# A change to a kernel

A Trainium2 kernel in Tile. Each change is traced through the code before it is run; then its result is given, and at the end why.

## The inputs

From the reference program:

~~~python
D_MODEL = 2048
BATCH = 1
SEQ = 256
DEPTH = 1
RWKV_HEAD_DIM = 64
RWKV_HEADS = (D_MODEL // 2) // RWKV_HEAD_DIM
RWKV_DIM = RWKV_HEADS * RWKV_HEAD_DIM
DECAY_LORA = 64
ICLR_LORA = 64
GATE_LORA = 160
ATTN_HEAD_DIM = 64
ATTN_Q_HEADS = (D_MODEL // 2) // ATTN_HEAD_DIM
ATTN_KV_HEADS = max(1, ATTN_Q_HEADS // 8)
ATTN_GROUP = ATTN_Q_HEADS // ATTN_KV_HEADS
WINDOW = 128
FFN_DIM = 4 * D_MODEL
NORM_EPS = 1e-6
RWKV_GN_EPS = 64e-5
N_BRANCHES = 2
RWKV_COLS = 3 * RWKV_DIM + DECAY_LORA + ICLR_LORA + GATE_LORA
ATTN_Q_COLS = ATTN_Q_HEADS * ATTN_HEAD_DIM
ATTN_KV_COLS = ATTN_KV_HEADS * ATTN_HEAD_DIM
ATTN_COLS = ATTN_Q_COLS + 2 * ATTN_KV_COLS
GATE_COLS = N_BRANCHES * D_MODEL
IN_COLS = RWKV_COLS + ATTN_COLS + GATE_COLS
kernel_name = "hybrid_rwkv7_swa_sink_alibi_block"
_first_inputs = setup_inputs
~~~

The reference program's inputs, by name, type and shape:

~~~text
x: float32 [1, 256, 2048]
c: float32 [1, 2048]
w_ada: float32 [1, 2048, 12288]
b_ada: float32 [1, 12288]
norm1_gain: float32 [1, 2048]
w_in: float32 [1, 2048, 8736]
b_in: float32 [1, 8736]
rwkv_mix: float32 [1, 3360]
rwkv_w0: float32 [1, 1024]
rwkv_w2: float32 [1, 64, 1024]
rwkv_a0: float32 [1, 1024]
rwkv_a2: float32 [1, 64, 1024]
rwkv_g2: float32 [1, 160, 1024]
rwkv_k_k: float32 [1, 1024]
rwkv_k_a: float32 [1, 1024]
rwkv_r_k: float32 [1, 16, 64]
rwkv_ln_w: float32 [1, 1024]
rwkv_ln_b: float32 [1, 1024]
attn_sinks: float32 [1, 16]
w_branch_rwkv: float32 [1, 1024, 2048]
w_branch_attn: float32 [1, 1024, 2048]
w_out: float32 [1, 2048, 2048]
norm2_gain: float32 [1, 2048]
w_up: float32 [1, 2048, 8192]
w_down: float32 [1, 8192, 2048]
final_gain: float32 [2048]
~~~

## The kernel

This version passes the check below. Parts that the changes do not touch are left out, as marked.

~~~python
import math
from contextlib import ExitStack
import numpy as np
import concourse.bass as bass
import concourse.tile as tile
from concourse import mybir
from concourse._compat import with_exitstack
F32 = mybir.dt.float32
F32R = mybir.dt.float32r
I32 = mybir.dt.int32
AF = mybir.ActivationFunctionType
ALU = mybir.AluOpType
AX = mybir.AxisListType
PSUM = bass.MemoryType.PSUM
P = 128
T = 256
D = 2048
KC = D // P
C = 1024
FFN = 4 * D
HQ = 16
WIN = 128
# ... lines 23 to 48 stand in the diff
KAPPA = -math.exp(-0.5)
O_R, O_K, O_V, O_WD, O_GD = 0, 1024, 2048, 3072, 3200
O_Q, O_AK, O_GR, O_GA = 3360, 4384, 4640, 6688
K_ID, K_ON, K_BO, K_MT, K_B2, K_LV, K_DI, K_RS, K_I16 = 0, 128, 256, 384, 512, 514, 578, 962, 1222
# ... lines 53 to 80 left out
def hybrid_block(ctx: ExitStack, tc, x, c, w_ada, b_ada, norm1_gain, w_in, b_in, rwkv_mix, rwkv_w0,
# ... lines 82 to 85 left out
    V, S, G, TE = nc.vector, nc.scalar, nc.gpsimd, nc.tensor
    const = ctx.enter_context(tc.tile_pool(name="const", bufs=1))
    wp = ctx.enter_context(tc.tile_pool(name="wp", bufs=2))
    hp = ctx.enter_context(tc.tile_pool(name="hp", bufs=1))
    mm = ctx.enter_context(tc.tile_pool(name="mm", bufs=NMM, space=PSUM))
    ax = ctx.enter_context(tc.tile_pool(name="ax", bufs=8 - NMM, space=PSUM))
    uid = [0]
    def nm(s):
        uid[0] += 1
        return f"{s}_{uid[0]}"
    def ps_mm():
        return mm.tile([P, 512], F32, tag="mm", name=nm("mm"))
    def ps_ax():
        return ax.tile([P, 512], F32, tag="ax", name=nm("ax"))
    kt = const.tile([P, K_I16], F32, name="kt")
    nc.sync.dma_start(kt[:, 0:2 * P], consts[:, 0:2 * P])
    ident = kt[:, K_ID:K_ID + P]
# ... lines 103 to 106 left out
    colC = const.tile([P, 112], F32, name="colC")
    cact = const.tile([P, KC], F32, name="cact")
    omm = const.tile([P, 27], F32, name="omm")
    bom = const.tile([P, 27], F32, name="bom")
    sc1 = const.tile([P, KC], F32, name="sc1")
    sh1 = const.tile([P, KC], F32, name="sh1")
    sc2 = const.tile([P, KC], F32, name="sc2")
    sh2 = const.tile([P, KC], F32, name="sh2")
    gtc = const.tile([P, 2 * KC], F32, name="gtc")
    kam = const.tile([P, 8], F32, name="kam")
    sinkb = const.tile([P, HQ], F32, name="sinkb")
    A_BR, A_BL, A_BQ, A_BK, A_BG, A_MX, A_ML, A_G1, A_C = 0, 24, 27, 35, 37, 69, 93, 96, 112
    B_W0, B_A0, B_KK, B_KA, B_RK, B_LW, B_LB, B_G2 = 0, 8, 16, 24, 32, 40, 48, 56
    mx_ctx = ExitStack()
# ... lines 121 to 129 stand in the diff
    rowB = tl("bt", (P,), 2)
    rowC = tl("kt", (P,), 2)
    rowc = tl("vt", (P,), 2)
    G.memset(rowA[:], 0.0)
    cpad = tl("in", (KC, 32), 2)
    G.memset(cpad[:], 0.0)
# ... lines 136 to 145 stand in the diff
    G.dma_start(rowA[26:27, 0:32], b_in[3328:3360].rearrange("(a b) -> a b", a=1))
    rows(rowA, A_BQ, b_in[O_Q:O_Q + 42 * P], 42)
    rows(rowA, A_MX, rwkv_mix[0:3328], 26)
    G.dma_start(rowA[95:96, 0:32], rwkv_mix[3328:3360].rearrange("(a b) -> a b", a=1))
    for r0, src, n in ((B_W0, rwkv_w0, 8), (B_A0, rwkv_a0, 8), (B_KK, rwkv_k_k, 8),
                       (B_KA, rwkv_k_a, 8), (B_RK, rwkv_r_k, 8), (B_LW, rwkv_ln_w, 8),
                       (B_LB, rwkv_ln_b, 8), (B_G2, norm2_gain, 16)):
        rows(rowB, r0, src, n)
    G.dma_start(sinkb[:], attn_sinks.rearrange("(a b) -> a b", a=1).broadcast_to([P, HQ]))
    pc = ps_ax()
    TE.transpose(pc[:, 0:KC], rowc[0:KC, :], kt[0:KC, K_ID:K_ID + KC])
    S.activation(cact[:], pc[:, 0:KC], AF.Tanh, scale=0.5)
    V.tensor_scalar(cact[:], cact[:], 1.0, 0.5, op0=ALU.add, op1=ALU.mult)
    V.tensor_tensor(cact[:], cact[:], pc[:, 0:KC], op=ALU.mult)
    V.tensor_copy(cpad[:, :, 0], cact[:])
    def ada_sum(acc, n, dst, c0, seg, gain):
        ps = ps_ax()
        for j in range(n):
            TE.matmul(ps[:, j:j + 1], lhsT=acc[:, j * P:(j + 1) * P], rhs=ones[:, 0:1], start=True, stop=True)
        o = dst[:, c0:c0 + n]
# ... lines 166 to 199 stand in the diff
    def rows_of(dst, wide, cols):
        V.tensor_copy(wide[:], cols.unsqueeze(2).broadcast_to([P, KC, P]))
        for j in range(4):
            ps = ps_ax()
            for i in range(4):
                TE.matmul(ps[:, i * P:(i + 1) * P], lhsT=wide[:, 4 * j + i, :], rhs=ident, start=True, stop=True)
            S.copy(dst[:, j * 512:(j + 1) * 512], ps[:])
    bg, att, rw = [], [], []
    rate = {"bg": 0.0, "att": 0.0, "rw": 0.0}
    owed = {"bg": 0.0, "att": 0.0, "rw": 0.0}
# ... lines 210 to 222 left out
    def finish(queue):
        while queue:
            advance(queue)
    def split(nk, width, load):
        step = max(1, 1024 // width)
        for a in range(0, nk, step):
            m = min(step, nk - a)
            raw = wp.tile([P, m, width], F32, tag="raw", bufs=RAWB, name=nm("raw"))
            load(raw, a, m)
            hi = wp.tile([P, m, width], F32R, tag="whi", bufs=4, name=nm("whi"))
            lo = wp.tile([P, m, width], F32R, tag="wlo", bufs=4, name=nm("wlo"))
# ... lines 234 to 240 stand in the diff
            for c0, n in cols:
                nc.sync.dma_start(raw[:, :, o:o + n],
                                  w.rearrange("(kc p) n -> p kc n", p=P)[:, k0 + a:k0 + a + m, c0:c0 + n])
                o += n
        for a, n, hi, lo in split(nk, width, load):
            for wt, xs in ((hi, (xh, xl)), (lo, (xh,))):
                for kk in range(n):
                    k = k0 + a + kk
# ... lines 249 to 255 stand in the diff
            pulse(0.5)
    def cols_product(w, kblocks, c0, widths, xh, xl):
        ps = ps_mm()
        for k0 in range(0, kblocks, 8):
            feed(w, k0, 8, [(c0, sum(widths))], [(ps, j, m) for j, m in enumerate(widths)], xh, xl, 0, kblocks - 1)
        return ps
    def rows_product(w, kb0, kblocks, c0, uh, ul, apart=False):
        pss = [ps_mm(), ps_ax()]
        wv = w.rearrange("(kc p) n -> p kc n", p=P)
        def part(tb, ks, pairs):
# ... lines 266 to 273 left out
        for a, n, hi, lo in split(kblocks, 512, load):
            ks = range(a, a + n)
# ... lines 276 to 284 left out
        for ks, pairs in late:
# ... lines 286 to 289 left out
    xn_ = [tl("ar", (4, T), 2) for _ in range(2)] + [tl(n, (2, T), 2) for n in ("vt", "bt") for _ in range(2)]
# ... lines 291 to 293 left out
    def rsqrt(y, x_, t, steps=3):
        V.tensor_scalar(t.bitcast(I32), x_.bitcast(I32), 1, None, op0=ALU.arith_shift_right)
        V.tensor_scalar(y.bitcast(I32), t.bitcast(I32), -1, 0x5f3759df, op0=ALU.mult, op1=ALU.add)
        for _ in range(steps):
# ... lines 298 to 326 stand in the diff
        ps = ps_ax()
        for i in range(2):
            for tb in range(2):
                k = 2 * k2 + i
                TE.transpose(ps[:, i * T + tb * P:i * T + (tb + 1) * P], xt[tb][:, k * P:(k + 1) * P], ident)
        S.copy(xnT(2 * k2, 2), ps[:])
    def halves(what):
        ts = [[hp.tile([P, 8, T], F32R, tag=f"{n}{i}", name=nm(what)) for i in range(2)] for n in ("hA", "hB")]
        return [(lambda k, t=t: t[k // 8][:, k % 8, :]) for t in ts]
    hA, hB = halves("h")
    def flat(t, g=0):
        return t[:, 2 * g:2 * g + 2, :].rearrange("p a b -> p (a b)")
# ... lines 339 to 345 stand in the diff
           [(("q", i), O_Q + 256 * i) for i in range(1, 4)] + \
           [((n, ss), o + 256 * ss) for ss in range(2, 2 + NKEY) for n, o in (("k", O_K), ("r", O_R), ("v", O_V))] + \
           [(("g", g), O_GR + 256 * g) for g in range(NSUM)]
    t_s1 = tl("p4", (4, T), 2)
    t_s2 = tl("p4", (4, T), 2)
    rest = [(t, i) for t in [tl("tt", (8, T), 2) for _ in range(2)] for i in range(4)]
    rest = [(t_s1, 0), (t_s1, 1), (t_s2, 0), (t_s2, 1)] + rest
    def shifted(dst, ps, m, j):
        mix, om = colA[0:m, A_MX + j:A_MX + j + 1], omm[0:m, j:j + 1]
        S.activation(dst[:, 1:T], ps[:, 1:T], AF.Identity, bias=colA[0:m, j:j + 1], scale=om)
        S.activation(dst[:, 0:1], ps[:, 0:1], AF.Identity, bias=bom[0:m, j:j + 1], scale=om)
        V.scalar_tensor_tensor(dst[:, 1:T], in0=ps[:, 0:T - 1], scalar=mix, in1=dst[:, 1:T],
# ... lines 358 to 364 stand in the diff
        for i in range(2):
            for t in sbd[j][i]:
                G.memset(t[:], 0.0)
    def c4(t):
        return t.rearrange("p (c t) -> p c t", c=NCH)
    def chunk(c):
        return slice(c * L, (c + 1) * L)
    def zipped(gens):
        gens = list(gens)
        while gens:
# ... lines 375 to 381 left out
    yr, spilled = {}, set()
    A_RKV = (("k", 8), ("r", 0), ("v", 16))
    def prep(ss, st):
# ... lines 385 to 389 left out
        for i in range(2):
# ... lines 391 to 393 left out
            aT, eN, kk = [p4[:, o * T:(o + 1) * T] for o in range(3)]
# ... lines 395 to 401 left out
            p1 = ps_ax()
# ... lines 403 to 450 left out
            while "sums" not in spilled:
                print("wait sums")
# ... lines 453 to 456 left out
            for h in range(2):
                pT = ps_ax()
                for c in range(NCH):
                    cp, p = c // 2, c % 2
                    a2 = ar[HS[h], i, c].rearrange("p a b -> p (a b)")
# ... lines 462 to 474 left out
            for n, (src, dst) in enumerate(((bn[:], "bt"), (ke, "kt"), (vT, "vt"))):
# ... lines 476 to 478 left out
                for cp in range(2):
                    TE.transpose(pbn[:, o + cp * P:o + (cp + 1) * P], src[:, cp * P:(cp + 1) * P], ident)
                S.copy(tok[dst][:, i].rearrange("p a b -> p (a b)"), pbn[:, o:o + T])
            yield
    BP = 16 * L + 16
    MP = 4 * BP
    scr = tc.dram_tile([2 * 2 * 8, MP], F32, name="scr")
    scr2 = tc.dram_tile([2, 2 * 2 * 8, MP], F32, name="scr2")
    def square(t):
        return t[:, 0:L * L].rearrange("u (s t) -> u s t", t=L)
# ... lines 489 to 499 stand in the diff
        x16 = tl("p4", (2, 16, 16), 2)
        tmp = tl("rs", (L,), 4)
        nc.sync.dma_start(x16[:, 0].rearrange("p a b -> p (a b)"), consts[:, K_I16:K_I16 + 256])
        yield
        for s in range(15):
            n, m = 15 - s, s + 1
            t_ = tmp[:, 0:n * m].rearrange("p (n m) -> p n m", m=m)
            G.tensor_tensor(t_, a16[:, s, m:16].unsqueeze(2).broadcast_to([P, n, m]),
                            x16[:, 0, s:s + 1, 0:m].broadcast_to([P, n, m]), op=ALU.mult)
            G.tensor_tensor(x16[:, 0, m:16, 0:m], x16[:, 0, m:16, 0:m], t_, op=ALU.add)
# ... lines 510 to 518 left out
        for _ in range(WAIT16):
# ... lines 520 to 557 left out
    def chain(j, st, dd):
# ... lines 559 to 561 left out
        for c in range(NCH):
# ... lines 563 to 586 left out
            for i in range(2):
# ... lines 588 to 606 left out
                for h in range(2):
                    o = slice(320 + h * L, 320 + (h + 1) * L)
                    u = 4 * i + 2 * h + cp
                    TE.matmul(pR[R, o], lhsT=tt[R, u, 1, L:P], rhs=vt[R, i, cp, chunk(h)], start=(h == 0),
                              stop=False, skip_group_check=True)
                    TE.matmul(pR[R, o], lhsT=tt[R, u, 0, L:P], rhs=rs[R, 1, chunk(h)], start=False,
                              stop=(c == 0), skip_group_check=True)
                if c:
                    TE.matmul(pR[R, 320:320 + P], lhsT=ar[:, i, c, 1, :], rhs=Sm[:], start=False,
                              stop=True, skip_group_check=True)
# ... lines 617 to 622 stand in the diff
            bs = tl("bs", (NCH, 6), 2)
            mv = tl("mv", (NCH, 2), 2)
            for c in range(NCH):
# ... lines 626 to 628 left out
            V.tensor_scalar(rd[:, 4:8], mv[:, :, 1], GN_EPS, None, op0=ALU.add)
# ... lines 630 to 633 left out
            for c in range(NCH):
                yc = y[:, i, chunk(c)]
                if N_ACT:
                    S.activation(yc, yc, AF.Identity, bias=rd[:, 4 + c:5 + c], scale=rd[:, c:c + 1])
                else:
                    V.tensor_scalar(yc, yc, mv[:, c, 0:1], rd[:, c:c + 1], op0=ALU.subtract, op1=ALU.mult)
            lg = tl("lg", (2, P), 2)
            cl = slice(b * P, (b + 1) * P)
            nc.sync.dma_start(lg[:, 0, :], rwkv_g2[0:P, cl])
            nc.sync.dma_start(lg[0:32, 1, :], rwkv_g2[P:P + 32, cl])
            yield
            pF = ps_ax()
# ... lines 646 to 652 stand in the diff
            V.tensor_tensor(yo[:], yo[:], st["bv"][:, i, :], op=ALU.add)
            V.tensor_tensor(yo[:], yo[:], pF[:, T:], op=ALU.mult)
            if ss < 2:
                nc.sync.dma_start(yrd[b], yo[:])
            else:
                split_y(b, yo[:])
            yield
    def split_y(b, yo):
        S.copy(yr["hi"][:, b, :], yo)
        V.tensor_tensor(yr["lo"][:, b, :], yo, yr["hi"][:, b, :].bitcast(F32), op=ALU.subtract)
    def rwkv(in0, in1):
# ... lines 664 to 670 stand in the diff
                for j in range(2):
                    for n in range(3):
                        nc.sync.dma_start(inp[j][:, n].rearrange("p a b -> p (a b)"), rkvd[3 * j + n])
            sts = [{"in": inp[j]} for j in range(2)]
            yield from zipped(last)
            yield from zipped(prep(ss + j, sts[j]) for j in range(2))
            dds = [tl("in", (12, 2, L), 2) for _ in range(2)]
            yield from inverse16(dds)
            yield from zipped(levels(sts[j], dds[j]) for j in range(2))
            yield from zipped(chain(j, sts[j], dds[j]) for j in range(2))
            last = [norm(ss + j, sts[j]) for j in range(2)]
        yr["hi"] = tl("tt", (8, T), 2, F32R)
        yr["lo"] = tl("tt", (8, T), 2, F32R)
        y0 = tl("ar", (4, T), 2)
        nc.sync.dma_start(y0[:], yrd[:].rearrange("b p t -> p b t"))
        for b in range(4):
# ... lines 687 to 699 stand in the diff
            TE.matmul(ps[:, 0:P], lhsT=qT[hs, 0:P], rhs=kd[hs, kv, 0:P], start=True, stop=True)
            TE.matmul(ps[:, P:W3], lhsT=qT[hs, P:T], rhs=kd[hs, kv, :], start=True, stop=True)
            V.scalar_tensor_tensor(sT[:, hh, :], in0=kt[:, K_DI:K_DI + W3],
                                   scalar=-(2.0 ** (-(2 * qb + hh + 1) / 2.0)), in1=ps[:, 0:W3],
                                   op0=ALU.mult, op1=ALU.add)
        yield
        V.tensor_reduce(m[:, 0:2], sT[:, :, 0:P], axis=AX.X, op=ALU.max)
        V.tensor_reduce(m[:, 2:4], sT[:, :, P:W3], axis=AX.X, op=ALU.max)
        sk = sinkb[:, 2 * qb:2 * qb + 2].rearrange("p (o h) -> p o h", o=1).broadcast_to([P, 2, 2])
        def m2(i):
            return m[:, 4 * i:4 * i + 4].rearrange("p (o h) -> p o h", o=2)
        V.tensor_tensor(m2(0), m2(0), sk, op=ALU.max)
        V.tensor_scalar(m[:, 4:8], m[:, 0:4], -1.0, None, op0=ALU.mult)
        V.tensor_tensor(m2(2), sk, m2(0), op=ALU.subtract)
        S.activation(m[:, 8:12], m[:, 8:12], AF.Exp)
        for n in range(2):
            for hh in range(2):
                o = sT[:, hh, 0:P] if n == 0 else sT[:, hh, P:W3]
                i = 2 * n + hh
                S.activation(o, o, AF.Exp, bias=m[:, 4 + i:5 + i], scale=1.0, accum_out=m[:, 12 + i:13 + i])
        V.tensor_tensor(m[:, 12:16], m[:, 12:16], m[:, 8:12], op=ALU.add)
        V.reciprocal(m[:, 16:20], m[:, 12:16])
        for n in range(2):
            for hh in range(2):
                o = sT[:, hh, 0:P] if n == 0 else sT[:, hh, P:W3]
                i = 16 + 2 * n + hh
# ... lines 726 to 732 stand in the diff
                TE.transpose(pt[:, kb * P:(kb + 1) * P], sT[:, hh, kb * P:(kb + 1) * P], ident)
            pT = pTs[:, hh, :]
            S.copy(pT, pt[:, 0:W3])
        if ASPLIT:
            yield
        for hh in range(2):
            pT = pTs[:, hh, :]
            hs = slice(hh * L, (hh + 1) * L)
            vs = slice(kv * L, (kv + 1) * L)
            TE.matmul(po[hs, 0:P], lhsT=vtok[:, 0, vs], rhs=pT[:, 0:P], start=True, stop=True)
# ... lines 743 to 756 stand in the diff
                yield from g
        else:
            yield from zipped(two)
    def begin_heads():
        shifted(tw, e_l[:, 0:T], P, 24)
        S.activation(tw[0:L, :], tw[0:L, :], AF.Tanh)
        shifted(sgd, e_l[:, T:2 * T], P, 25)
        S.activation(sgd[:], sgd[:], AF.Tanh, scale=0.5)
        V.tensor_scalar(sgd[:], sgd[:], 1.0, 0.5, op0=ALU.add, op1=ALU.mult)
        in0, in1 = [tl("in", (3, 2, T), 2) for _ in range(2)]
        for n, ((_, a_b), e) in enumerate(zip(A_RKV, (e_k, e_r, e_v))):
            for i in range(2):
                shifted(in0[:, n, i, :], e[:, i * T:(i + 1) * T], P, a_b + i)
        for n, (_, a_b) in enumerate(A_RKV):
            t, o = rest[n]
            for i in range(2):
                shifted(in1[:, n, i, :], t[:, 2 * o + i, :], P, a_b + 2 + i)
# ... lines 774 to 784 stand in the diff
            for hh in range(2):
                G.tensor_copy(kd[HS[hh], kv, :], kvf[HS[kv], 0, :])
        ps = ps_ax()
        for kb in range(2):
            TE.transpose(ps[:, kb * P:(kb + 1) * P], kvf[:, 1, kb * P:(kb + 1) * P], ident)
        S.copy(vtok[:].rearrange("p a b -> p (a b)"), ps[:, 0:2 * P])
        for q2 in range(4):
            att.append(pair(q2, q0 if q2 == 0 else None))
    drain(first)
    nc.sync.dma_start(kt[:, 2 * P:], consts[:, 2 * P:K_I16])
    for row, colt, n in ((rowA, colA, P), (rowB, colB, 72)):
        pa = ps_ax()
        TE.transpose(pa[:, 0:n], row[0:n, :], kt[0:n, K_ID:K_ID + n])
# ... lines 798 to 800 left out
    V.tensor_scalar(colB[:, B_W0:B_W0 + 16], colB[:, B_W0:B_W0 + 16], 0.5, None, op0=ALU.mult)
    V.tensor_scalar(colB[:, B_KA:B_KA + 8], colB[:, B_KA:B_KA + 8], 0.5, None, op0=ALU.mult)
    V.tensor_scalar(kam[:], colB[:, B_KA:B_KA + 8], -1.0, 1.0, op0=ALU.mult, op1=ALU.add)
# ... lines 804 to 813 stand in the diff
        for i in range(2):
# ... lines 815 to 833 stand in the diff
                if part == 0:
# ... lines 835 to 841 stand in the diff
                    elif what == "g":
                        gate_out(n, t, o)
                    elif what == "q":
                        for j in range(2):
                            S.activation(t[:, j, :], t[:, j, :], AF.Identity, bias=q8[:, 2 * n + j:2 * n + j + 1],
                                         scale=0.125)
                        nc.sync.dma_start(qd[n], o)
            if part == 3 and g2 == 2:
                finish(bg)
                begin_heads()
                begin_attention()
                rate["rw"], rate["att"] = RATE_RW, RATE_ATT
        finish(bg)
    bg.append(ada_vec(2, gtc[:, 0:KC]))
    bg.append(ada_vec(4, sc2, colB[:, B_G2:B_G2 + KC]))
    bg.append(ada_vec(3, sh2))
    mad = tc.dram_tile([8, P, 2 * T], F32, name="mad")
    def gates(g):
        ps = cols_product(w_in, KC, O_GR + g * 256, [P, P], hA, hB)
        gate_out(g, tl("gr", (2, T), 3), ps)
# ... lines 862 to 897 stand in the diff
    rate["bg"] = RATE_BG2
    print("rw left", len(rw))
    finish(rw)
    mhi, mlo = halves("m")
    yh, yl = [(lambda k, t=t: t[:, k, :]) for t in (yr["hi"], yr["lo"])]
# ... lines 903 to 909 stand in the diff
        V.scalar_tensor_tensor(o, in0=o, scalar=1.0, in1=ps[:], op0=ALU.add, op1=ALU.mult)
        V.tensor_tensor(o, o, flat(ma), op=ALU.add)
        for i in range(2):
            k = 2 * g + i
            S.copy(mhi(k), t[:, i, :])
            V.tensor_tensor(mlo(k), t[:, i, :], mhi(k).bitcast(F32), op=ALU.subtract)
    mx_ctx.close()
    ml = ctx.enter_context(tc.tile_pool(name="ml", bufs=1, reuse_waits="tile"))
# ... lines 918 to 952 stand in the diff
    for tb in range(2):
        TE.matmul(ps[:, tb * P:(tb + 1) * P], lhsT=rb[:, tb, :], rhs=ident, start=True, stop=True)
# ... lines 955 to 977 stand in the diff
        return u
    def down(g, u):
        for cg in range(4):
            cs_ = slice(cg * 512, (cg + 1) * 512)
            last = g == NG - 1
            if last:
                for tb in range(2):
                    o = acc[:, tb, cs_]
                    V.tensor_tensor(o, o, gt2[:, cs_], op=ALU.mult)
                    V.tensor_tensor(o, o, x1[:, tb, cs_], op=ALU.add)
            pss = rows_product(w_down, g * 8, 8, cg * 512, *[(lambda k, a=a: u[:, a, k, :]) for a in range(2)],
                               apart=(last and cg == 3))
            for tb in range(2):
                o = acc[:, tb, cs_]
                if g == 0:
                    S.copy(o, pss[tb][:])
                elif not last:
                    V.tensor_tensor(o, o, pss[tb][:], op=ALU.add)
                else:
                    t = ml.tile([P, 512], F32, tag="tt", bufs=2, name=nm("tt"))
# ... lines 998 to 1016 stand in the diff
        if g == NG - 2:
            finish(bg)
            wide = ml.tile([P, KC, P], F32, tag="fg", name="wide2")
            gt2 = ml.tile([P, D], F32, tag="gt", name="gt2")
            rows_of(gt2, wide, gtc[:, KC:])
            fg = ml.tile([P, D], F32, tag="fg", name="fg")
            nc.sync.dma_start(fg[:], final_gain.rearrange("(a b) -> a b", a=1).broadcast_to([P, D]))
# ... lines 1024 to 1029 left out
def kernel(**inputs):
# ... lines 1031 to 1034 left out
    for name in _INS:
# ... lines 1036 to 1042 left out
        args.append(nc.dram_tensor(f"in_{name}_dram", a.shape, mybir.dt.from_np(a.dtype), kind="ExternalInput").ap())
    k = _constants()
    arrays["consts_dram"] = k
    args.append(nc.dram_tensor("consts_dram", k.shape, F32, kind="ExternalInput").ap())
    args.append(nc.dram_tensor("out_0_dram", (T, D), F32, kind="ExternalOutput").ap())
# ... lines 1048 to 1051 left out
~~~

## The check

Each version is built for the chip and then run in the instruction-level simulator with its race detector on. The run must end, and the outputs must be finite and agree with the reference within bounds. A version can fail by a data race, a semaphore race, a deadlock, NaN or inf, wrong values, a read of memory that it has not written, or a refusal by the build. The simulator fills memory that was never written with NaN and refuses most reads of bytes that still belong to an earlier tile. Tile gives a tile its slot at its first write; tiles of one tag take their slots in the order in which the code first writes them, while other ready work may be reordered; a deadlock over slots is found when the kernel is built. The race detector takes semaphore waits and drains, with what follows from them, as order. Queue order serves between TensorE's matmuls and transposes, except in the row-tile case below; on another engine it does not order a compute instruction's write after an earlier compute instruction's read, whatever the distance. It also counts as data races, when nothing orders them, two engines on one PSUM bank and 32-partition quadrant, reads included; two matmuls from different row tiles of one tiling mode into one bank and quadrant; and two Pool instructions in which different Q7 cores both read or both write the same 16 partitions, the cores being counted from each operand's start partition. A wait on an engine's compute instruction covers its earlier compute instructions. Most reads of SBUF or PSUM bytes last written under another tensor's name are refused, padding included.

## Change 1, to the kernel above

~~~diff
--- before.py
+++ after.py
@@ -23,26 +23,33 @@
 L = 64
 RAWB = 7
 NACC = 2
+PE_PARTS = 0
 NMM = 4
 NSUM = 2
 NKEY = 0
-GD2 = 1
+GD2 = 3
 FINE = 0
 U_ACT = 1
 N_ACT = 1
 RATE_BG3 = 0.5
+RATE_Z = 2.0
+NZ = 3
+ZB = 4
+RATE_N2 = 2.0
 NG1 = 3
 RATE_BG2 = 0.3
-RATE_BG = 0.8
+RATE_BG = 0.9
 RATE_ADA = 1.5
 RATE_ATT = 1.0
-NFIRST = 14
+SL = (2, 2, 4, 4, 4)
+SEG0 = 1
+NPRE = 0
+NFIRST = 4
 RATE_RW = 1.2
 WAIT16 = 3
 CSPLIT = 0
 ASPLIT = 0
 SEQ_ATT = 0
-PE_SEGS = ()
 NCH = T // L
 NORM_EPS = 1e-6
 GN_EPS = 64e-5
@@ -121,9 +128,10 @@
     mx = mx_ctx.enter_context(tc.tile_pool(name="mx", bufs=1, reuse_waits="tile"))
     def tl(tag, shape=(T,), bufs=1, dt=F32):
         return mx.tile([P] + list(shape), dt, tag=tag, bufs=bufs, name=nm(tag))
-    def ada_tile(seg, part, q):
-        t = wp.tile([P, 2, 512], F32, tag="raw", bufs=RAWB, name=nm("ada"))
-        nc.sync.dma_start(t[:], w_ada[q * 256:(q + 1) * 256, seg * D + part * 512:seg * D + (part + 1) * 512]
+    def ada_tile(seg, k0, n, q):
+        m = 8 // n
+        t = wp.tile([P, m, n * P], F32, tag="raw", bufs=RAWB, name=nm("ada"))
+        nc.sync.dma_start(t[:], w_ada[q * m * P:(q + 1) * m * P, seg * D + k0 * P:seg * D + (k0 + n) * P]
                           .rearrange("(a p) n -> p a n", p=P))
         return t
     rowA = tl("vt", (P,), 2)
@@ -136,10 +144,11 @@
     def rows(dst, r0, src, n):
         G.dma_start(dst[r0:r0 + n, :], src.rearrange("(a b) -> a b", b=P))
     nc.sync.dma_start(rowc[0:16, :], c.rearrange("(a b) -> a b", b=P))
-    ahead = [ada_tile(1, 0, q) for q in range(6)]
     xt = [tl("tt", (D,), 2) for _ in range(2)]
+    ahead = [ada_tile(SEG0, 0, SL[0], q) for q in range(NPRE)]
     for tb in range(2):
         nc.sync.dma_start(xt[tb][:], x[tb * P:(tb + 1) * P, :])
+    ahead += [ada_tile(SEG0, 0, SL[0], q) for q in range(NPRE, SL[0] * 2)]
     rows(rowC, 0, b_ada, 96)
     rows(rowC, 96, norm1_gain, 16)
     rows(rowA, A_BR, b_in[0:3328], 26)
@@ -166,34 +175,36 @@
         V.tensor_tensor(o, ps[:, 0:n], colC[:, seg * KC + c0:seg * KC + c0 + n], op=ALU.add)
         if gain is not None:
             V.scalar_tensor_tensor(o, in0=o, scalar=1.0, in1=gain[:, c0:c0 + n], op0=ALU.add, op1=ALU.mult)
-    def ada_pe(seg, part, dst, gain):
+    def ada_pe(seg, k0, n, dst, gain):
         pg = ps_ax()
-        for q in range(8):
-            t = ahead.pop(0) if ahead else ada_tile(seg, part, q)
-            for a in range(2):
-                o = 32 * (2 * (q % 2) + a)
-                TE.matmul(pg[o:o + 32, :], lhsT=cpad[:, 2 * q + a, :], rhs=t[:, a, :],
-                          start=(q < 2), stop=(q >= 6))
+        for q in range(2 * n):
+            t = ahead.pop(0) if ahead else ada_tile(seg, k0, n, q)
+            for a in range(8 // n):
+                kb = 8 // n * q + a
+                o = 32 * (kb % 4)
+                TE.matmul(pg[o:o + 32, 0:n * P], lhsT=cpad[:, kb, :], rhs=t[:, a, :],
+                          start=(kb < 4), stop=(kb >= 12))
             yield
         acc = wp.tile([P, 512], F32, tag="acc", bufs=NACC, name=nm("acc"))
-        S.copy(acc[:], pg[:])
-        ada_sum(acc, 4, dst, 4 * part, seg, gain)
-    def ada_dve(seg, part, dst, gain):
+        S.copy(acc[:, 0:n * P], pg[:, 0:n * P])
+        ada_sum(acc, n, dst, k0, seg, gain)
+    def ada_dve(seg, k0, n, dst, gain):
         acc = wp.tile([P, 512], F32, tag="acc", bufs=NACC, name=nm("acc"))
-        for q in range(8):
-            t = ada_tile(seg, part, q)
-            for a in range(2):
-                ck = cact[:, 2 * q + a:2 * q + a + 1]
-                if q == 0 and a == 0:
-                    V.tensor_scalar(acc[:], t[:, a, :], ck, None, op0=ALU.mult)
+        o = acc[:, 0:n * P]
+        for q in range(2 * n):
+            t = ada_tile(seg, k0, n, q)
+            for a in range(8 // n):
+                kb = 8 // n * q + a
+                ck = cact[:, kb:kb + 1]
+                if kb == 0:
+                    V.tensor_scalar(o, t[:, a, :], ck, None, op0=ALU.mult)
                 else:
-                    V.scalar_tensor_tensor(acc[:], in0=t[:, a, :], scalar=ck, in1=acc[:],
-                                           op0=ALU.mult, op1=ALU.add)
-            yield
-        ada_sum(acc, 4, dst, 4 * part, seg, gain)
+                    V.scalar_tensor_tensor(o, in0=t[:, a, :], scalar=ck, in1=o, op0=ALU.mult, op1=ALU.add)
+            yield
+        ada_sum(acc, n, dst, k0, seg, gain)
     def ada_vec(seg, dst, gain=None):
-        for part in range(4):
-            yield from (ada_pe if seg in PE_SEGS else ada_dve)(seg, part, dst, gain)
+        for k0 in range(0, KC, 4):
+            yield from ada_dve(seg, k0, 4, dst, gain)
     def drain(g):
         for _ in g:
             pass
@@ -234,7 +245,7 @@
             S.copy(hi[:], raw[:])
             V.tensor_tensor(lo[:], raw[:], hi[:].bitcast(F32), op=ALU.subtract)
             yield a, m, hi, lo
-    def feed(w, k0, nk, cols, blocks, xh, xl, begin, end):
+    def feed(w, k0, nk, cols, blocks, xh, xl, begin, end, tw=T):
         width = sum(m for _, _, m in blocks)
         def load(raw, a, m):
             o = 0
@@ -249,7 +260,7 @@
                     o = 0
                     for ps, j, m in blocks:
                         for xx in xs:
-                            TE.matmul(ps[0:m, j * T:(j + 1) * T], lhsT=wt[:, kk, o:o + m], rhs=xx(k),
+                            TE.matmul(ps[0:m, j * tw:(j + 1) * tw], lhsT=wt[:, kk, o:o + m], rhs=xx(k),
                                       start=(k == begin and xx is xh and wt is hi and j == 0),
                                       stop=(k == end and wt is lo), skip_group_check=True)
                         o += m
@@ -298,29 +309,37 @@
             V.tensor_tensor(t, y, y, op=ALU.mult)
             V.scalar_tensor_tensor(t, in0=t, scalar=-0.5, in1=x_, op0=ALU.mult, op1=ALU.mult)
             V.scalar_tensor_tensor(y, in0=t, scalar=1.5, in1=y, op0=ALU.add, op1=ALU.mult)
+    def rstd_col(dst, ss, more, n, h, t):
+        V.tensor_scalar(h, ss, 0.5 / n, more, op0=ALU.mult, op1=ALU.add)
+        V.tensor_scalar(t.bitcast(I32), h.bitcast(I32), 1, None, op0=ALU.arith_shift_right)
+        V.tensor_scalar(dst.bitcast(I32), t.bitcast(I32), -1, 0x5f3759df - 0x400000 - 2 ** 31, op0=ALU.mult, op1=ALU.add)
+        for _ in range(3):
+            V.tensor_scalar(t, dst, dst, h, op0=ALU.mult, op1=ALU.mult)
+            V.scalar_tensor_tensor(dst, in0=t, scalar=-1.5, in1=dst, op0=ALU.add, op1=ALU.mult)
     def rstd_of(dst, ss, n, eps, t):
         V.tensor_scalar(ss, ss, 1.0 / n, eps, op0=ALU.mult, op1=ALU.add)
         rsqrt(dst, ss, t)
     def modulated(part):
-        gemv = ada_pe if part == 0 else ada_dve
-        yield from gemv(1, part, sc1, colC[:, 96:96 + KC])
-        yield from gemv(0, part, sh1, None)
-        for k in range(4 * part, 4 * part + 4):
+        k0, n = sum(SL[:part]), SL[part]
+        gemv = ada_pe if part <= PE_PARTS else ada_dve
+        for seg in ((1, 0) if SEG0 else (0, 1)):
+            yield from gemv(seg, k0, n, *((sc1, colC[:, 96:96 + KC]) if seg else (sh1, None)))
+        for k in range(k0, k0 + n):
             t = xnT(k)
             S.activation(t, t, AF.Identity, bias=sh1[:, k:k + 1], scale=sc1[:, k:k + 1])
             S.copy(hA(k), t)
             V.tensor_tensor(hB(k), t, hA(k).bitcast(F32), op=ALU.subtract)
     first = modulated(0)
-    for _ in range(6):
-        next(first)
     pa = ps_ax()
     TE.transpose(pa[:, 0:112], rowC[0:112, :], kt[0:112, K_ID:K_ID + 112])
     V.tensor_copy(colC[:], pa[:, 0:112])
-    for _ in range(NFIRST - 6):
+    for _ in range(NPRE):
         next(first)
     for tb in range(2):
         S.activation(sq, xt[tb][:], AF.Square, accum_out=st_s[:, tb:tb + 1])
     rstd_of(st_s[:, 2:4], st_s[:, 0:2], D, NORM_EPS, st_s[:, 4:6])
+    for _ in range(NFIRST - NPRE):
+        next(first)
     S.activation(xt[0][:], xt[0][:], AF.Copy, scale=st_s[:, 2:3])
     V.tensor_scalar(xt[1][:], xt[1][:], st_s[:, 3:4], None, op0=ALU.mult)
     for k2 in range(KC // 2):
@@ -339,7 +358,7 @@
     e_l, e_k, e_r, e_v, e_kv, e_q = [ps_mm() for _ in range(NMM)] + [ps_ax() for _ in range(6 - NMM)]
     kept = ((e_l, O_WD, e_kv, O_AK), (e_k, O_K, e_r, O_R), (e_v, O_V, e_q, O_Q))
     q8 = const.tile([P, 8], F32, name="q8")
-    grd = tc.dram_tile([16, P, 2 * T], F32, name="grd")
+    grd = tc.dram_tile([8, P, 2 * T], F32, name="grd")
     qd = tc.dram_tile([4, P, 2 * T], F32, name="qd")
     rkvd = tc.dram_tile([6, P, 2 * T], F32, name="rkvd")
     sums = [(("k", 1), O_K + 256), (("r", 1), O_R + 256), (("v", 1), O_V + 256)] + \
@@ -358,7 +377,8 @@
                                op0=ALU.mult, op1=ALU.add)
     tw = mx.tile([P, T], F32, name="tw")
     sgd = mx.tile([P, T], F32, name="sgd")
-    sgd2 = mx.tile([32, T], F32, name="sgd2")
+    kd = mx.tile([P, 2, T], F32, name="kd")
+    sgd2 = kd[0:32, 0, :]
     HS = [slice(0, L), slice(L, 2 * L)]
     sbd = [[[mx.tile([P, P], F32, name=nm("sbd")) for _ in range(2)] for i in range(2)] for j in range(2)]
     for j in range(2):
@@ -489,11 +509,11 @@
     def blocks16(t):
         return t.rearrange("u (q e) -> (u q) e", q=4)[:, 0:16 * L].rearrange("b (s t) -> b s t", t=L)[:, :, 0:16]
     def zero_inverses():
-        z = tl("sT", (BP // 2,), 2)
-        G.memset(z[:], 0.0)
+        z = arena[0][:, 2 * W3:2 * W3 + BP // 2]
+        G.memset(z, 0.0)
         for n in range(2):
             for h in range(2):
-                nc.sync.dma_start(scr2[n].rearrange("u (q e) -> (u q) e", q=4)[:, h * BP // 2:(h + 1) * BP // 2], z[:])
+                nc.sync.dma_start(scr2[n].rearrange("u (q e) -> (u q) e", q=4)[:, h * BP // 2:(h + 1) * BP // 2], z)
     def inverse16(dds):
         a16 = tl("lg", (16, 16), 2)
         nc.sync.dma_start(a16[:], blocks16(scr[:]))
@@ -617,6 +637,9 @@
                 S.copy(y[R, i, cp, :], pR[R, 320:320 + P])
             yield
     def norm(ss, st):
+        while "gd2" not in spilled:
+            print("wait gd2")
+            yield
         y = st["y"][:].rearrange("p i c n -> p i (c n)")
         for i in range(2):
             b = 2 * ss + i
@@ -646,7 +669,7 @@
             for cp in range(2):
                 TE.transpose(pF[:, cp * P:(cp + 1) * P], y[:, i, cp * P:(cp + 1) * P], ident)
             TE.matmul(pF[:, T:], lhsT=lg[:, 0, :], rhs=sgd[:], start=True, stop=False)
-            TE.matmul(pF[:, T:], lhsT=lg[0:32, 1, :], rhs=sgd2[:], start=False, stop=True)
+            TE.matmul(pF[:, T:], lhsT=lg[0:32, 1, :], rhs=sgd2, start=False, stop=True)
             yo = tl("yn", (T,), 2)
             S.activation(yo[:], pF[:, 0:T], AF.Identity, bias=colB[:, B_LB + b:B_LB + b + 1],
                          scale=colB[:, B_LW + b:B_LW + b + 1])
@@ -664,7 +687,7 @@
         inp, last = [in0, in1], []
         for ss in (0, 2):
             if ss:
-                while len(spilled) < 7:
+                while len(spilled - {'gd2'}) < 7:
                     print("wait")
                     yield
                 inp = [tl("in", (3, 2, T), 2) for _ in range(2)]
@@ -687,13 +710,19 @@
             split_y(b, y0[:, b, :])
         yield from zipped(last)
     W3 = 3 * P
-    kd = mx.tile([P, 2, T], F32, name="kd")
     vtok = mx.tile([P, 2, P], F32, name="vtok")
     yad = tc.dram_tile([8, P, T], F32, name="yad")
+    arena = [tl("a1", (8 * T,)), tl("a2", (8 * T,))]
+    def slot(a, o, n, shape):
+        return arena[a][:, o:o + n].rearrange("p (a b) -> p a b", a=shape)
+    sTs = [slot(0, i * 2 * W3, 2 * W3, 2) for i in range(2)]
+    yas = [arena[0][:, 4 * W3 + i * T:4 * W3 + (i + 1) * T] for i in range(2)]
+    pTs = slot(1, 0, 2 * W3, 2)
+    qas = [slot(1, 2 * W3 + i * 2 * T, 2 * T, 2) for i in range(2)]
     def attention(qb, qT):
         kv = (2 * qb) // 8
         m = tl("m", (20,), 4)
-        sT = tl("sT", (2, W3), 2)
+        sT = sTs[qb % 2]
         for hh in range(2):
             hs = slice(hh * L, (hh + 1) * L)
             ps = ps_ax()
@@ -726,7 +755,6 @@
                 S.activation(o, o, AF.Copy, scale=m[:, i:i + 1])
         yield
         po = ps_ax()
-        pTs = tl("pT", (2, W3))
         for hh in range(2):
             pt = ps_ax()
             for kb in range(3):
@@ -743,14 +771,14 @@
             for kb in range(2):
                 TE.matmul(po[hs, P:T], lhsT=vtok[:, kb, vs], rhs=pT[:, (1 + kb) * P:(2 + kb) * P],
                           start=(kb == 0), stop=(kb == 1))
-        yo = tl("ya", (T,), 2)
-        S.copy(yo[:], po[:, 0:T])
-        nc.sync.dma_start(yad[qb], yo[:])
+        yo = yas[qb % 2]
+        S.copy(yo, po[:, 0:T])
+        nc.sync.dma_start(yad[qb], yo)
         yield
     def pair(q2, qT=None):
         if qT is None:
-            qT = tl("qa", (2, T), 2)
-            nc.sync.dma_start(flat(qT), qd[q2])
+            qT = qas[q2 % 2]
+            nc.sync.dma_start(qT.rearrange("p a b -> p (a b)"), qd[q2])
         two = [attention(2 * q2 + i, qT[:, i]) for i in range(2)]
         if SEQ_ATT:
             for g in two:
@@ -774,11 +802,11 @@
         rw.append(rwkv(in0, in1))
         zero_inverses()
     def begin_attention():
-        kvf = tl("sT", (2, T), 2)
+        kvf = slot(0, 0, 2 * T, 2)
         for i in range(2):
             S.activation(kvf[:, i, :], e_kv[:, i * T:(i + 1) * T], AF.Identity,
                          bias=colA[:, A_BK + i:A_BK + i + 1], scale=1.0)
-        q0 = tl("qa", (2, T), 2)
+        q0 = qas[0]
         for i in range(2):
             S.activation(q0[:, i, :], e_q[:, i * T:(i + 1) * T], AF.Identity, bias=q8[:, i:i + 1], scale=0.125)
         for kv in range(2):
@@ -804,10 +832,12 @@
     V.tensor_scalar(omm[:], colA[:, A_MX:A_MX + 27], -1.0, 1.0, op0=ALU.mult, op1=ALU.add)
     V.tensor_tensor(bom[:], omm[:], colA[:, 0:27], op=ALU.mult)
     V.tensor_scalar(q8[:], colA[:, A_BQ:A_BQ + 8], 0.125, None, op0=ALU.mult)
-    def gate_out(g, t, src):
+    def gate_of(g, t, src):
         for i in range(2):
             bc = 2 * g + i
             S.activation(t[:, i, :], src[:, i * T:(i + 1) * T], AF.Tanh, bias=bgh[:, bc:bc + 1], scale=0.5)
+    def gate_out(g, t, src):
+        gate_of(g, t, src)
         nc.sync.dma_start(grd[g], flat(t))
     def keys_out(ss, n, src):
         t = tl("gr", (2, T), 3)
@@ -815,19 +845,19 @@
             shifted(t[:, i, :], src[:, i * T:(i + 1) * T], P, A_RKV[n][1] + 2 * ss + i)
         nc.sync.dma_start(rkvd[3 * (ss - 2) + n], flat(t))
         spilled.add((ss, n))
-    for part in range(4):
-        k0 = 4 * part
-        if part < 3:
+    for part, nk in enumerate(SL):
+        k0, last = sum(SL[:part]), part == len(SL) - 1
+        if not last:
             bg.append(modulated(part + 1))
-            rate["bg"] = RATE_ADA
+            rate["bg"] = RATE_ADA * SL[part + 1] / nk
         for p0, c0, p1, c1 in kept:
-            feed(w_in, k0, 4, [(c0, 256), (c1, 256)], [(p, j, P) for p in (p0, p1) for j in range(2)],
+            feed(w_in, k0, nk, [(c0, 256), (c1, 256)], [(p, j, P) for p in (p0, p1) for j in range(2)],
                  hA, hB, 0, KC - 1)
         for g2 in range(0, len(sums), 2):
             two = sums[g2:g2 + 2]
             ps = [ps_ax() for _ in two]
-            feed(w_in, k0, 4, [(c, 256) for _, c in two], [(p, j, P) for p in ps for j in range(2)],
-                 hA, hB, k0, k0 + 3)
+            feed(w_in, k0, nk, [(c, 256) for _, c in two], [(p, j, P) for p in ps for j in range(2)],
+                 hA, hB, k0, k0 + nk - 1)
             for a, ((what, n), _) in enumerate(two):
                 t, j = rest[g2 + a]
                 o = flat(t, j)
@@ -835,7 +865,7 @@
                     S.copy(o, ps[a][:])
                 else:
                     V.tensor_tensor(o, ps[a][:], o, op=ALU.add)
-                if part == 3:
+                if last:
                     t = t[:, 2 * j:2 * j + 2, :]
                     if what in "krv" and n > 1:
                         keys_out(n, "krv".index(what), o)
@@ -862,36 +892,37 @@
     def gd2():
         ps = cols_product(w_in, KC, O_WD + 256, [32], hA, hB)
         shifted(sgd2, ps[0:32, 0:T], 32, 26)
-        S.activation(sgd2[:], sgd2[:], AF.Tanh, scale=0.5)
-        V.tensor_scalar(sgd2[:], sgd2[:], 1.0, 0.5, op0=ALU.add, op1=ALU.mult)
+        S.activation(sgd2, sgd2, AF.Tanh, scale=0.5)
+        V.tensor_scalar(sgd2, sgd2, 1.0, 0.5, op0=ALU.add, op1=ALU.mult)
     def keyed(ss):
         for n in range(3):
             keys_out(ss, n, cols_product(w_in, KC, (O_K, O_R, O_V)[n] + ss * 256, [P, P], hA, hB))
     spilled.add("sums")
     rate["bg"] = RATE_BG
     left = list(range(NSUM, 16))
-    if GD2 == 0:
-        gd2()
     for g in left[:NG1]:
         gates(g)
     for ss in range(2 + NKEY, 4):
         keyed(ss)
-    if GD2 == 1:
-        gd2()
-    for g in left[NG1:]:
+        if ss == GD2:
+            print("att left", len(att))
+            finish(att)
+            gd2()
+            spilled.add("gd2")
+    for g in left[NG1:8 - NSUM]:
         gates(g)
-    print("att left", len(att))
-    finish(att)
-    yh, yl = halves("ya")
+    yh, yl = [(lambda k, t=t: t[:, k, :]) for t in [tl(n, (8, T), 1, F32R) for n in ("a1", "a2")]]
     for q2 in range(4):
-        t = tl("qa", (2, T), 2)
+        t = tl("gr", (2, T), 3)
         nc.sync.dma_start(t[:], yad[2 * q2:2 * q2 + 2].rearrange("b p t -> p b t"))
         for i in range(2):
             S.copy(yh(2 * q2 + i), t[:, i, :])
             V.tensor_tensor(yl(2 * q2 + i), t[:, i, :], yh(2 * q2 + i).bitcast(F32), op=ALU.subtract)
     for g in range(8):
         t = tl("gr", (2, T), 3)
-        nc.sync.dma_start(flat(t), grd[8 + g])
+        gate_of(8 + g, t, cols_product(w_in, KC, O_GA + g * 256, [P, P], hA, hB))
+        if g == 7:
+            rate["bg"] = RATE_BG2
         ps = cols_product(w_branch_attn, 8, g * 256, [P, P], yh, yl)
         V.scalar_tensor_tensor(flat(t), in0=flat(t), scalar=1.0, in1=ps[:], op0=ALU.add, op1=ALU.mult)
         nc.sync.dma_start(mad[g], flat(t))
@@ -903,7 +934,7 @@
     for g in range(8):
         t = tl("gr", (2, T), 3)
         nc.sync.dma_start(flat(t), grd[g])
-        ma = tl("sT", (2, T), 2)
+        ma = tl("in", (2, T), 2)
         nc.sync.dma_start(flat(ma), mad[g])
         ps = cols_product(w_branch_rwkv, 8, g * 256, [P, P], yh, yl)
         o = flat(t)
@@ -918,35 +949,60 @@
     x1 = ml.tile([P, 2, D], F32, name="x1")
     for tb in range(2):
         nc.sync.dma_start(x1[:, tb, :], x[tb * P:(tb + 1) * P, :])
-    acc = ml.tile([P, 2, D], F32, name="accd")
-    x1T = ml.tile([P, KC, T], F32, tag="ug", bufs=2, name="x1T")
+    x1T = ml.tile([P, KC, T], F32, tag="ug", bufs=3, name="x1T")
+    TW = T + 2
+    zhi = ml.tile([P, KC, TW], F32R, tag="acc", name="zhi")
+    zlo = ml.tile([P, KC, TW], F32R, tag="ug", bufs=3, name="zlo")
     wide = ml.tile([P, KC, P], F32, tag="fg", name="wide1")
     gt1 = ml.tile([P, D], F32, tag="gt", name="gt1")
     V.tensor_scalar(gtc[:, 0:KC], gtc[:, 0:KC], 0.5, None, op0=ALU.mult)
-    rows_of(gt1, wide, gtc[:, 0:KC])
     ss2 = ml.tile([P, 16], F32, name="ss2")
+    def scaled(ks):
+        for k in ks:
+            V.tensor_scalar(x1T[:, k, :], x1T[:, k, :], sc2[:, k:k + 1], None, op0=ALU.mult)
+            S.copy(zhi[:, k, 0:T], x1T[:, k, :])
+            V.tensor_tensor(zlo[:, k, 0:T], x1T[:, k, :], zhi[:, k, 0:T].bitcast(F32), op=ALU.subtract)
+            yield
+    def turned(cg):
+        for k in (cg * 4, cg * 4 + 2):
+            ps = ps_ax()
+            for i in range(2):
+                for tb in range(2):
+                    TE.transpose(ps[:, i * T + tb * P:i * T + (tb + 1) * P],
+                                 x1[:, tb, (k + i) * P:(k + i + 1) * P], ident)
+            S.copy(x1T[:, k:k + 2, :].rearrange("p a b -> p (a b)"), ps[:])
     rate["bg"] = RATE_BG3
     for cg in range(4):
         if cg == 3:
             print("bg left", len(bg))
             finish(bg)
+            sh2w = sh2.unsqueeze(2).broadcast_to([P, KC, 2])
+            S.copy(zhi[:, :, T:TW], sh2w)
+            V.tensor_tensor(zlo[:, :, T:TW], sh2w, zhi[:, :, T:TW].bitcast(F32), op=ALU.subtract)
+            bg.append(scaled(range(12)))
+            rate["bg"] = RATE_Z
         pss = rows_product(w_out, 0, KC, cg * 512, mhi, mlo, apart=(cg == 3))
+        if cg == 0:
+            rows_of(gt1, wide, gtc[:, 0:KC])
         cs_ = slice(cg * 512, (cg + 1) * 512)
         for tb in range(2):
             t = ml.tile([P, 512], F32, tag="tt", bufs=2, name=nm("tt"))
             V.tensor_tensor(t[:], pss[tb][:], gt1[:, cs_], op=ALU.mult)
             V.tensor_tensor(x1[:, tb, cs_], x1[:, tb, cs_], t[:], op=ALU.add)
             S.activation(t[:], x1[:, tb, cs_], AF.Square, accum_out=ss2[:, tb * 4 + cg:tb * 4 + cg + 1])
-        for k2 in range(2):
-            ps = ps_ax()
-            for i in range(2):
-                k = cg * 4 + k2 * 2 + i
-                for tb in range(2):
-                    TE.transpose(ps[:, i * T + tb * P:i * T + (tb + 1) * P], x1[:, tb, k * P:(k + 1) * P], ident)
-            k = cg * 4 + k2 * 2
-            S.copy(x1T[:, k:k + 2, :].rearrange("p a b -> p (a b)"), ps[:])
+        if cg < 3:
+            turned(cg)
+    finish(bg)
+    rate["bg"] = 0.0
+    zps = [(ps_mm if i < NMM else ps_ax)() for i in range(2 * NZ)]
+    zh, zl = [(lambda k, t=t: t[:, k, :]) for t in (zhi, zlo)]
+    feed(w_up, 0, 8, [(0, 2 * P)], [(ps, 0, P) for ps in zps[0:2]], zh, zl, 0, KC - 1, TW)
     V.tensor_reduce(ss2[:, 8:10], ss2[:, 0:8].rearrange("p (a b) -> p a b", a=2), axis=AX.X, op=ALU.add)
     rstd_of(ss2[:, 10:12], ss2[:, 8:10], D, NORM_EPS, ss2[:, 14:16])
+    turned(3)
+    for _ in scaled(range(12, KC)):
+        pass
+    feed(w_up, 8, ZB, [(0, 2 * P)], [(ps, 0, P) for ps in zps[0:2]], zh, zl, 0, KC - 1, TW)
     rb = ml.tile([P, 2, P], F32, name="rb")
     S.copy(rb[:], ss2[:, 10:12].unsqueeze(2).broadcast_to([P, 2, P]))
     ps = ps_ax()
@@ -955,23 +1011,43 @@
     rbc = ml.tile([P, T], F32, name="rbc")
     S.copy(rbc[:], ps[:, 0:T])
     hA, hB = halves("h2")
-    for k in range(KC):
-        V.scalar_tensor_tensor(x1T[:, k, :], in0=x1T[:, k, :], scalar=sc2[:, k:k + 1], in1=rbc[:],
-                               op0=ALU.mult, op1=ALU.mult)
-        S.activation(hA(k), x1T[:, k, :], AF.Identity, bias=sh2[:, k:k + 1], scale=1.0)
-        V.scalar_tensor_tensor(hB(k), in0=x1T[:, k, :], scalar=sh2[:, k:k + 1],
-                               in1=hA(k).bitcast(F32), op0=ALU.add, op1=ALU.subtract)
+    def normed():
+        for k in range(KC):
+            V.tensor_tensor(x1T[:, k, :], x1T[:, k, :], rbc[:], op=ALU.mult)
+            S.activation(hA(k), x1T[:, k, :], AF.Identity, bias=sh2[:, k:k + 1], scale=1.0)
+            V.scalar_tensor_tensor(hB(k), in0=x1T[:, k, :], scalar=sh2[:, k:k + 1],
+                                   in1=hA(k).bitcast(F32), op0=ALU.add, op1=ALU.subtract)
+            yield
+    bg.append(normed())
+    rate["bg"] = RATE_N2
+    if ZB < 8:
+        feed(w_up, 8 + ZB, 8 - ZB, [(0, 2 * P)], [(ps, 0, P) for ps in zps[0:2]], zh, zl, 0, KC - 1, TW)
+    for z in range(1, NZ):
+        for k0 in (0, 8):
+            feed(w_up, k0, 8, [(z * 2 * P, 2 * P)], [(ps, 0, P) for ps in zps[2 * z:2 * z + 2]], zh, zl, 0, KC - 1, TW)
+    finish(bg)
+    acc = ml.tile([P, KC, TW], F32, tag="acc", name="accd").rearrange("p a b -> p (a b)")[:, 0:2 * D]
+    acc = acc.rearrange("p (a b) -> p a b", a=2)
+    zs = ml.tile([P, 2 * NZ], F32, name="zs")
+    for j in range(2 * NZ):
+        S.copy(zs[:, j:j + 1], zps[j][:, T:T + 1])
     bg.append(ada_vec(5, gtc[:, KC:]))
-    rate['bg'] = 0.4
+    rate["bg"] = 0.4
     NG = 8
     def up(g):
-        u = ml.tile([P, 2, 8, T], F32R, tag="ug", bufs=2, name=nm("u"))
+        u = ml.tile([P, 2, 8, T], F32R, tag="ug", bufs=3, name=nm("u"))
         for c2 in range(4):
-            ps = cols_product(w_up, KC, g * 1024 + c2 * 256, [P, P], hA, hB)
             t = ml.tile([P, 512], F32, tag="tt", bufs=2, name=nm("tt"))
+            if g == 0 and c2 < NZ:
+                for j in range(2):
+                    b, tj = 2 * c2 + j, t[:, j * T:(j + 1) * T]
+                    V.tensor_tensor(tj, zps[b][:, 0:T], rbc[:], op=ALU.mult)
+                    S.activation(tj, tj, AF.Relu, bias=zs[:, b:b + 1], scale=1.0)
+            else:
+                ps = cols_product(w_up, KC, g * 1024 + c2 * 256, [P, P], hA, hB)
+                S.activation(t[:], ps[:], AF.Relu)
             uh = u[:, 0, 2 * c2:2 * c2 + 2, :].rearrange("p a b -> p (a b)")
             ul = u[:, 1, 2 * c2:2 * c2 + 2, :].rearrange("p a b -> p (a b)")
-            S.activation(t[:], ps[:], AF.Relu)
             V.tensor_tensor(t[:], t[:], t[:], op=ALU.mult)
             S.copy(uh, t[:])
             V.tensor_tensor(ul, t[:], uh.bitcast(F32), op=ALU.subtract)
@@ -998,19 +1074,28 @@
                     V.tensor_tensor(t[:], pss[tb][:], gt2[:, cs_], op=ALU.mult)
                     V.tensor_tensor(o, o, t[:], op=ALU.add)
                     S.activation(t[:], o, AF.Square, accum_out=ss2[:, tb * 4 + cg:tb * 4 + cg + 1])
-                    V.tensor_tensor(o, o, fg[:, cs_], op=ALU.mult)
+                    if cg < 3:
+                        V.tensor_tensor(o, o, fg[:, cs_], op=ALU.mult)
+                    if cg == 2:
+                        h = ss2[:, 8 + tb:9 + tb]
+                        V.tensor_reduce(h, ss2[:, 4 * tb:4 * tb + 3], axis=AX.X, op=ALU.add)
+                        V.tensor_scalar(h, h, 0.5 / D, 0.5 * NORM_EPS, op0=ALU.mult, op1=ALU.add)
                     if cg == 3:
                         finish_tokens(tb)
     def finish_tokens(tb):
-        V.tensor_reduce(ss2[:, 8 + tb:9 + tb], ss2[:, 4 * tb:4 * tb + 4], axis=AX.X, op=ALU.add)
-        rstd_of(ss2[:, 12 + tb:13 + tb], ss2[:, 8 + tb:9 + tb], D, NORM_EPS, ss2[:, 14 + tb:15 + tb])
-        for hf in range(2):
-            cs_ = slice(hf * 1024, (hf + 1) * 1024)
-            if hf:
-                S.activation(acc[:, tb, cs_], acc[:, tb, cs_], AF.Copy, scale=ss2[:, 12 + tb:13 + tb])
+        o = acc[:, tb, :]
+        r = ss2[:, 12 + tb:13 + tb]
+        rstd_col(r, ss2[:, 4 * tb + 3:4 * tb + 4], ss2[:, 8 + tb:9 + tb], D, ss2[:, 10 + tb:11 + tb], ss2[:, 14 + tb:15 + tb])
+        for q, n in enumerate((512, 1024, 512)):
+            c0 = (1536, 0, 1024)[q]
+            oq = o[:, c0:c0 + n]
+            if q == 0:
+                V.scalar_tensor_tensor(oq, in0=oq, scalar=r, in1=fg[:, c0:c0 + n], op0=ALU.mult, op1=ALU.mult)
+            elif q == 1:
+                S.activation(oq, oq, AF.Copy, scale=r)
             else:
-                V.tensor_scalar(acc[:, tb, cs_], acc[:, tb, cs_], ss2[:, 12 + tb:13 + tb], None, op0=ALU.mult)
-            nc.sync.dma_start(out[tb * P:(tb + 1) * P, cs_], acc[:, tb, cs_])
+                V.tensor_scalar(oq, oq, r, None, op0=ALU.mult)
+            nc.sync.dma_start(out[tb * P:(tb + 1) * P, c0:c0 + n], oq)
     prev = up(0)
     for g in range(NG):
         nxt = up(g + 1) if g + 1 < NG else None
~~~

### Trace

1. Diff in order.
- Constants: `PE_PARTS = 0`, `GD2 = 3`, `SL = (2, 2, 4, 4, 4)`, `NFIRST = 4`, `NPRE = 0`, `NZ = 3`, `ZB = 4`, new rates; `PE_SEGS` goes.
- `ada_tile`, `ada_pe`, `ada_dve` take `k0, n`; tag `raw`, `acc`, PSUM tag `ax`.
- `ahead` is loaded after `xt`. `feed` gains `tw`.
- `rstd_col` is new. `modulated` uses `SL`; the `next(first)` calls move.
- `grd` has 8 entries. `sgd2` becomes `kd[0:32, 0, :]`.
- `zero_inverses` and attention use two arenas, tags `a1`, `a2`. `norm` waits for `gd2`.
- `gate_of` is split from `gate_out`. The part loop becomes `enumerate(SL)`, with `last`.
- `gd2()` runs after `finish(att)`; attention gates are computed beside `w_branch_attn`.
- `ma` moves to tag `in`. The FFN head gets `zhi`, `zlo`, `zps`, `normed`. The tail uses `rstd_col`.

2. AdaLN tiles. For n = 2, m = 4, the tile is [P,4,256], 1024 elements per partition, as for n = 4 (2 x 512). Rows `q*m*P` for q = 0..3 cover 0..2047. `kb = 4q + a` runs 0..15 and `o = 32 * (kb % 4)`. `start=(kb < 4)` starts each quadrant once, at q = 0; `stop=(kb >= 12)` closes each at q = 3. For n = 4, kb = 2q + a gives the old order. `ahead` holds 4 tiles for segment 1, k0 = 0, exactly what the first `ada_pe` pops. `ada_sum(acc, n, dst, k0, seg, gain)` writes columns k0..k0+n-1. Closed.

3. Startup PSUM. With 4 `ax` slots, do the 8 transpose tiles of `xn` still leave room? `xn_` tiles on `vt` and `bt` may wait for `rowA` and `rowB`, holding two `ax` tiles. `pg` is released by `S.copy(acc[:, 0:n * P], pg[:, 0:n * P])`, which needs neither row. Two slots remain for the ada sums and for `pa`, whose transposes free the rows. Closed.

4. Arenas. W3 = 384, arena 2048 elements. `sTs` is 0..767 and 768..1535; `yas` is 1536..2047. `pTs` is 0..767 and `qas` 768..1791 of the second. `z` is 768..1287, since BP = 1040. `pTs` is shared by two zipped attentions, but `ASPLIT = 0` puts no yield between its write and the matmuls that read it. Closed.

5. `sgd2` over `kd`. `finish(att)` precedes `gd2()`, so the reads of `kd` are traced before the overwrite and Tile orders them. `GD2 = 3` is reached in `range(2, 4)`. `len(spilled - {'gd2'}) < 7` counts "sums" and six keys. Closed.

6. Gates. `left[:3]` is 2, 3, 4 and `left[3:6]` is 5, 6, 7; with 0 and 1 from `sums` this fills the eight entries of `grd`. `gate_of(8 + g, ...)` reads `w_in` at 6688 + 256g, with `bgh` columns 16..31. Closed.

7. Part loop by hand. `for part, nk in enumerate(SL)` gives part 0: k 0..1; part 1: k 2..3; part 2: k 4..7; part 3: k 8..11; part 4: k 12..15. `last` is true only for part 4. Does anything still name the old last part? Between the hunk at 835-841 and the one at 862 stands the unchanged line `if part == 3 and g2 == 2:`, followed by `finish(bg)`, `begin_heads()`, `begin_attention()`. The offset of both neighbouring hunks is +30, so nothing there changed. It now fires with k 12..15 still to come.

8. Values read there. `shifted(tw, e_l[:, 0:T], P, 24)` and the reads of `e_k`, `e_r`, `e_v`, `e_kv`, `e_q` take sums over 12 of 16 blocks. `in1` takes `rest[0..2]`, also short by four blocks. Nothing repeats these reads after part 4. Wrong values are certain if the kernel gets that far.

9. DRAM read there. `qd[n]` is written only under `if last:`. `sums` has 3 + 3 + 2 = 8 entries; index 3, `("q", 1)`, belongs to g2 = 2 of part 4. Pair 0 has three yields per attention. From the trigger to that write come g2 = 4 and 6 of part 3, three kept feeds and two sums feeds of part 4: 7 feeds of 2 split items, with at least `pulse(0.5)` each at `RATE_ATT = 1.0`. Pair 1, with `nc.sync.dma_start(..., qd[q2])`, can be traced before the write. The body of `pulse` and `zipped` is left out, so the trip is probable, not fixed.

10. Slots after the early trigger. `t_s1` and `t_s2` take both slots of tag `p4` and hold `rest[0..3]`, that is k1, r1, v1 and q1. In the old order their last accesses came by g2 = 2 of the last part, before or with `begin_heads`. Now `V.tensor_tensor(o, ps[a][:], o, op=ALU.add)` touches them again in part 4, g2 = 0 and 2. Meanwhile `rate["rw"] = RATE_RW` is on, and pulses of part 3 (g2 = 4, 6) and of the kept feeds of part 4, about 10 split items, trace `prep`. `prep` cuts `aT, eN, kk` from `p4` and then calls `p1 = ps_ax()`.

11. Does that close a cycle? The `p4` tile of `prep` cannot get its slot until the part 4 adds on `t_s1` or `t_s2` are done. Those adds read `ps_ax` tiles whose first write is in part 4. Tiles of tag `ax` are first written in code order, so these come after the `ax` tiles of `prep` traced earlier. An `ax` tile of `prep` that needs `p4` data, or whose slot is freed only by a write into `p4`, waits for the add; the add waits for its own `ax` tile behind it. `e_kv` and `e_q` also hold two of four `ax` slots until the kept feeds of part 4, so part 3's g2 = 4 and 6 leave none spare. The lines of `prep` that tie `p1` to `p4` are left out, but `kk` and `p1` stand in one loop body, and each of the later `pT` tiles follows them.

12. Remaining places. `zps` takes 6 tiles, 4 `mm` and 2 `ax`; `ps_ax` for turning and the row broadcast has 2 more. Each z bank gets 258 columns, under 512. For g = 0, `zs` adds W·sh2 after scaling by `rbc`, matching the modulated product. `zlo` and `x1T` take two of three `ug` slots; `u(0)` takes the third and `u(1)` takes one that `x1T` or `zlo` frees. `acc` follows `zhi` after the z feeds. In `rstd_col`, h is half the mean; the constant with -2^31 gives a negative seed and the step y(hy² - 1.5) flips sign three times, ending positive. Both are sound as far as printed.

13. Ranking. The root is the stale `part == 3`. Wrong values are certain in a run that ends; the unwritten `qd` read is probable in the simulator; the `p4`/`ax` slot cycle would be found at the build, before either. The forecast is a deadlock at the build, with the early read and wrong values behind it.

Verdict before the run: it deadlocks (chance of passing: 3 in 100).

### Result

The version deadlocked.

~~~text
DeadlockException: Deadlock detected!
Tile p4_302_2051 (needed by I-2059, InstMemset from kernel.py::426) is waiting for a slot of tag 'p4' of pool 'mx' (bufs=2); all of that tag's slots are held by p4_40_238, p4_41_239.
Tile whi_379_2609 (needed by I-2611, InstTensorCopy from kernel.py::245) is waiting for a slot of tag 'whi' of pool 'wp' (bufs=4); all of that tag's slots are held by whi_319_2088, whi_322_2119, whi_371_2511, whi_374_2542.
Tile ax_316_2083 (needed by I-2092, InstMatmult from kernel.py::263) is waiting for a slot of tag 'ax' of pool 'ax' (bufs=4); all of that tag's slots are held by ax_304_2055, ax_305_2057, ax_314_2073, ax_315_2075.
Tile ada_417_2907 (needed by I-2908, InstDMACopy from kernel.py::134) is waiting for a slot of tag 'raw' of pool 'wp' (bufs=7); all of that tag's slots are held by raw_378_2606, raw_381_2637, raw_392_2713, raw_395_2744, raw_400_2785, raw_403_2816, raw_413_2876.
Tile lw_782_5758 (needed by I-5759, InstDMACopy from kernel.py::420) is waiting for a slot of tag 'lw' of pool 'mx' (bufs=2); all of that tag's slots are held by lw_447_3156, lw_451_3168.
If the tiles on a line above must be live at the same time, raise bufs= for their tag or give some of them another tag.
  line 1133, in kernel: with tile.TileContext(nc) as tc:
~~~

## Trying a fix

Steps 7, 10 and 11 found this fault. `p4_302_2051`, needed by I-2059, lacks a slot because `p4_40_238` and `p4_41_239`, likely `t_s1` and `t_s2`, hold both; ax_316_2083 waits likewise. The trigger must follow the last part, so its condition needs `last`.

~~~diff
--- before.py
+++ after.py
@@ -877,5 +877,5 @@
                                          scale=0.125)
                         nc.sync.dma_start(qd[n], o)
-            if part == 3 and g2 == 2:
+            if last and g2 == 2:
                 finish(bg)
                 begin_heads()
~~~

With `last`, `begin_heads` and `begin_attention` are traced only in part 4, after the `kept` feeds and after the final adds on `rest[0..3]`. The `p4` tiles can then be released, the heads read complete sums, and `qd[1]` is written before pair 1 reads it. No tile is added. The risk is a second fault behind the build error, in the arenas, the late `gd2()` or the `zps` head; each looks sound as printed. Chance of passing: 86 in 100.

The patched version passed the check.

The run confirms that with `last` the version builds and passes; it was not run on a chip. The patch cures the fault and adds no wait beyond what the complete sums require. It gives up only the overlap of the heads with the rest of part 3 and the start of part 4, which was never valid. The printed `if part == 0:` is right as it stands. The tile names given to `p4_40_238` and `p4_41_239` were a guess, marked likely.

## Why change 1 failed

The rule that decides is Tile's: tiles of one tag are first written in code order, and a slot passes on only after the last use of the tile that holds it. With four equal parts, `part == 3` was the last part, so the final adds into `rest[0..3]` were traced before `begin_heads()`. With five parts the `p4` tiles of `prep` were traced earlier and waited for the adds of part 4 on `t_s1` and `t_s2`. Those adds wait for their own `ax` tiles, which come in code order behind `ax_316_2083`, and that tile waits for four earlier `ax` tiles. That these four belong to `prep` is inferred from their numbers, and that their slots are freed only by a write into its `p4` is likely, since those lines are left out. More `bufs` for `p4` would leave the heads with incomplete sums.

On a chip. The build stops while the instructions are being ordered, so no program exists and nothing reaches a chip.

The trace in hindsight. The forecast of a deadlock at the build was right. Step 7 decided it, by finding the unchanged `part == 3`; steps 10 and 11 reached the circle of `p4` and `ax` that the message prints.

Step 11 rested on left-out lines of `prep`; the message supports it. Its remark on `e_kv` and `e_q` is no link of the final circle: the four `ax` tiles that the message names as holders are numbered from 304 on, so they are all later tiles. Step 9 rested on the left-out code of `pulse` and `zipped`. Its early read of `qd` and the short sums of step 8 were never run, since the build stopped first. In the patched version the trigger comes after the q1 store and the last kept feeds. Its pass also supports steps 2 to 6 and 12 as far as the check reaches, though no run tested those hunks alone.

To carry over. When a change alters the number of parts in a loop, look for literal part indices left in unchanged lines, and check which accumulators and tag slots are still in use when the work they trigger begins.
